# A change to a kernel

A Trainium2 kernel in raw Bass. Each change is traced through the code before it is run; then its result is given, and at the end why.

## The inputs

From the reference program:

~~~python
D_MODEL = 1024
BATCH = 1
SEQ = 1024
DEPTH = 1
MIX_WIDTH = D_MODEL
ATT_WIDTH = MIX_WIDTH // 2
POOL_WIDTH = MIX_WIDTH - ATT_WIDTH
HEAD_DIM = 64
N_Q_HEADS = ATT_WIDTH // HEAD_DIM
N_KV_HEADS = 2
Q_PER_KV = N_Q_HEADS // N_KV_HEADS
KV_WIDTH = N_KV_HEADS * HEAD_DIM
Q_BLOCK = 128
GRID_W = 64
AXIS_ROPE_DIM = HEAD_DIM // 2
ROPE_THETA = 10000.0
POOL_WINDOWS = (2, 4, 8, 16)
N_POOL_GROUPS = len(POOL_WINDOWS)
POOL_GROUP_DIM = POOL_WIDTH // N_POOL_GROUPS
IN_PROJ_WIDTH = ATT_WIDTH + 2 * KV_WIDTH + POOL_WIDTH
D_FF = 2816
CONV_W = 3
N_MOD = 6
EPS = 1e-6
CTX_LEN = 256
W_CONV = 512
W_FNO = 512
N_FGROUPS = 4
N_HEADS = 8
W_ATTN = N_HEADS * HEAD_DIM
WIN_H = 8
WIN_W = 16
Q_BLOCK_W = 16
K_BLOCK_W = 2 * WIN_W
N_BRANCH = 3
NEG_INF = -1e30
D_IN = 4 * W_CONV + 2 * W_FNO + 4 * W_ATTN + N_BRANCH * D_MODEL
KV_LO = 4 * W_CONV + 2 * W_FNO + W_ATTN
KV_HI = KV_LO + 2 * W_ATTN
_drawn_inputs = setup_inputs
def setup_inputs(seed=0):
    out = dict(first_inputs(seed))
    for name, value in second_inputs(seed + 1).items():
        if name != "x":
            out[name + "_2"] = value
    return out
def setup_inputs(seed=0):
    import zlib
    import numpy as np
    out = dict(_drawn_inputs(seed))
    spreads = {}
    factors = {'b_ada': 5.099,
     'norm1_g': 8.0,
     'q_norm_g': 8.0,
     'k_norm_g': 8.0,
     'pool_scale': 2.876,
     'norm2_g': 8.0,
     'conv_b': 8.0,
     'ctx_2': 6.136,
     'c_ctx_2': 2.859,
     'norm_g_2': 3.98,
     'b_ada_2': 8.0,
     'b_in_2': 8.0,
     'b_conv_2': 64.0,
     'rpb_2': 200.0}
    for name, (base, spread) in spreads.items():
        noise = np.random.default_rng([zlib.crc32(name.encode()), seed]).standard_normal(out[name].shape)
        drawn = base * np.exp(spread * noise) if base else spread * noise
        out[name] = __import__('jax').numpy.asarray(drawn.astype(out[name].dtype))
    for name, factor in factors.items():
        out[name] = (out[name] * factor).astype(out[name].dtype)
    return out
~~~

## The kernel

This version passes the check below. Parts that the changes do not touch are left out, as marked.

~~~python
import math
from contextlib import ExitStack, contextmanager
import numpy as np
import concourse.bass as bass
from concourse import mybir
F32 = mybir.dt.float32
F32R = mybir.dt.float32r
ACT = mybir.ActivationFunctionType
ALU = mybir.AluOpType
AX = mybir.AxisListType
P = 128
D = 1024
T = 1024
KD = D // P
TT = T // P
HALF = 512
# ... lines 17 to 26 left out
KH, KW, QW = 8, 32, 16
NLOC = 12 * KW
NB = GRID // QW
# ... lines 30 to 32 left out
KCS = [min(max(n * QW - 8, 0), GRID - KW) for n in range(NB)]
# ... lines 34 to 49 left out
IN_ORDER = ("k", "p0", "q0", "p1", "m0", "q1", "p2", "m1", "q2", "p3", "m2", "q3", "m3", "v")
MIX_AT = [IN_ORDER.index(f"m{g}") for g in range(4)]
POOL_AT = [IN_ORDER.index(f"p{g}") for g in range(4)]
TURN_AT = [IN_ORDER.index(name) for name in ("k", "q0", "q1", "q2", "q3")]
# ... lines 54 to 59 stand in the diff
_n = N_OUT1 + KD
for _g in GROUPS:
    N_UP.append(_n)
    N_DOWN.append(_n + 2 * _g)
# ... lines 64 to 66 left out
N_GF = N_F + 8
N_GC = N_GF + 16
N_A = N_GC + 16
N_GA = N_A + 16
# ... lines 71 to 77 stand in the diff
    NVEC += _w
_CONSTS = [("ident", 128), ("headmean", 128), ("rot", 128), ("headsel", 2), ("one", 1), ("eps", 1), ("zero", 1), ("edge", 64)]
CCOL, NCONST = {}, 0
for _name, _w in _CONSTS:
    CCOL[_name] = NCONST
    NCONST += _w
class Steps:
    def __init__(self, eng, sem):
        self.eng, self.sem, self.done, self.before = eng, sem, 0, 0
    def did(self, ins):
        ins.then_inc(self.sem, 1)
        self.done += 1
    def settle(self):
        self.eng.wait_ge(self.sem, self.before + self.done)
    @contextmanager
    def loop(self, count, each):
        first = self.done
# ... lines 95 to 97 left out
        assert self.done - first == each, (self.done - first, each)
        self.before, self.done = 0, first + count * each
def build(nc, A, out):
    ctx = ExitStack()
    with ctx:
        BASE = 16512
        def at(name, kb, shape, dt=F32):
            return nc.alloc_sbuf_tensor_at(name, shape, dt, offset=BASE + int(kb * 1024))
        def sem(name):
            return ctx.enter_context(nc.semaphore(name))
# ... lines 108 to 116 left out
        SQ = [at(f"SQ{s}", 64 + 4 * s, [P, T]) for s in range(2)]
# ... lines 118 to 121 left out
        C1B = at("C1B", 80, [P, D])
# ... lines 123 to 126 left out
        ADA1 = [at(f"ADA1{j}", 96 + 16 * j, [P, 4, D]) for j in range(4)]
        C1A = at("C1A", 188, [P, D])
        SQS = at("SQS", 72, [P, T])
        SQ1 = at("SQ1", 64, [P, KD, T])
        ADA2 = [at(f"ADA2{s}", kb, [P, 2, D]) for s, kb in enumerate((8, 152))]
        C2B = [at(f"C2B{v}", 120 + 4 * v, [P, D]) for v in range(2)]
# ... lines 133 to 171 left out
        S = at("S", 0, [P, KD, T])
# ... lines 173 to 176 left out
        ADA5 = at("ADA5", 108, [P, PER_CHUNK, D])
        JUNK = at("JUNK", 144, [P, D])
        C1D = at("C1D", 148, [P, D])
        C2D = [at(f"C2D{v}", 152 + 4 * v, [P, D]) for v in range(2)]
        ADA4 = [at(f"ADA4{s}", 32 + 16 * s, [P, 4, D]) for s in range(2)]
# ... lines 182 to 190 left out
        small = 200 + 1.5625 + 1.8125
        MOD1 = at("MOD1", small, [P, 48])
        MOD2 = at("MOD2", small + 0.1875, [P, 24, 2])
        A1 = at("A1", small + 0.375, [P, KD])
        A2 = at("A2", small + 0.40625, [P, KD])
        A3 = at("A3", small + 0.4375, [P, KD, 2])
        SD = at("SD", small + 0.59375, [P, TT])
        RS = at("RS", small + 0.625, [P, TT])
        QSD = at("QSD", small + 0.65625, [P, TT, NQ])
        RSN = at("RSN", small + 1.15625, [P, TT, NQ])
        NIL = at("NIL", small + 0.5625, [P, 1])
        RC2 = at("RC2", small + 0.5, [P, 2])
        SD2 = at("SD2", small + 0.53125, [P, 2])
        MX = at("MX", small + 1.40625, [P, 8])
        NBI = at("NBI", small + 1.4375, [P, 8])
        SUM = at("SUM", small + 1.46875, [P, 8])
# ... lines 207 to 212 stand in the diff
        def con(name, w, j=0):
            return CON[:, CCOL[name] + j:CCOL[name] + j + w]
        ident, one, eps, zero = con("ident", P), con("one", 1), con("eps", 1), con("zero", 1)
        acc = ctx.enter_context(nc.psum_tensor("acc", [P, 2, T], F32))
        turn = ctx.enter_context(nc.psum_tensor("turn", [P, T], F32))
        bank6 = ctx.enter_context(nc.psum_tensor("bank6", [P, HALF], F32))
        bank7 = ctx.enter_context(nc.psum_tensor("bank7", [P, HALF], F32))
        turns = [turn[:, 0:HALF], turn[:, HALF:], bank7[:, :]]
        consts_in, x_in, rope_in = sem("consts_in"), [sem(f"x_in{k}") for k in range(KD)], sem("rope_in")
        cond_in, cond_ready = sem("cond_in"), sem("cond_ready")
        ada1_in = [sem(f"ada1_in{k}") for k in range(KD)]
        ada2_in = [sem("ada2_in0"), sem("ada2_in1")]
        ada4_in, ada5_in = [sem("ada4_in0"), sem("ada4_in1")], sem("ada5_in")
        ada_used = sem("ada_used")
# ... lines 227 to 229 left out
        act_step, dve_step, pool_step = sem("act_step"), sem("dve_step"), sem("pool_step")
        sq_ready, sq_used = sem("sq_ready"), sem("sq_used")
        sd_ready, rs_ready, rb_done = sem("sd_ready"), sem("rs_ready"), sem("rb_done")
# ... lines 233 to 239 stand in the diff
        mixh_ready = sem("mixh_ready")
        kst_act, kst_dve = sem("kst_act"), sem("kst_dve")
        vt_done, vh_ready, vl_ready = sem("vt_done"), sem("vh_ready"), sem("vl_ready")
# ... lines 243 to 276 left out
        def _(sp):
            def load_w(n, slot, name, index, k, first=False):
                if not first:
# ... lines 280 to 284 left out
            sp.dma_start(VEC[:, :], A["vecs"]).then_inc(consts_in, 16)
            sp.dma_start(CON[:, :], A["consts"]).then_inc(consts_in, 16)
            sp.dma_start(C1A[:, :], A["conds"][0]).then_inc(cond_in, 16)
# ... lines 288 to 290 left out
            for k in range(KD):
                if k == 1:
                    for _ in range(2):
                        load_w(w8, w8, "w8", w8, KD, first=True)
                        w8 += 1
                sp.dma_start(ADA1[k // 2][:, 2 * (k % 2):2 * (k % 2) + 2, :], A["ada"][2 * k:2 * k + 2].rearrange("a p i -> p a i")
                             ).then_inc(ada1_in[k], 16)
# ... lines 298 to 300 left out
            sp.wait_ge(mods_ready, 2)
            sp.dma_start(COS[:, :], A["rope"][0]).then_inc(rope_in, 16)
            sp.dma_start(SIN[:, :], A["rope"][1]).then_inc(rope_in, 16)
            sp.wait_ge(mods_ready, 4)
            for v in range(2):
                sp.dma_start(C2B[v][:, :], A["conds"][1 + v]).then_inc(cond_in, 16)
            def load_ada2(h):
                if h >= 2:
                    sp.wait_ge(ada_used, 16 + 2 * h - 2)
                sp.dma_start(ADA2[h % 2][:, :, :], A["ada"][48 + 2 * h:50 + 2 * h].rearrange("a p i -> p a i")
# ... lines 311 to 313 left out
            sp.wait_ge(mods_ready, KD)
# ... lines 315 to 327 left out
            def load_ada4(j):
                if j >= 2:
                    sp.wait_ge(ada_used, 28 + 4 * (j - 1))
                i = ADA_LATE[4 * j]
                sp.dma_start(ADA4[j % 2][:, :, :], A["ada"][i:i + 4].rearrange("a p i -> p a i")).then_inc(ada4_in[j % 2], 16)
# ... lines 333 to 344 left out
            for g, gk in enumerate(GROUPS):
                for s in range(2):
                    load_w(N_UP[g] + s, s, "w8", w8 + s, KD)
                if g == 0:
# ... lines 349 to 351 left out
                    for c in range(4):
                        if c > 0:
                            for n in range(2, 6) if c == 1 else range(2 * c + 2, 2 * c + 4):
                                load_w(n + N_UP[0], n % 2, "w8", n + w8, KD)
                            sp.wait_ge(ada_used, 52 + PER_CHUNK * c)
# ... lines 357 to 368 left out
                name, first = ("w8", w8) if gk == KD else ("w6", 0)
# ... lines 370 to 434 left out
        def _(pool):
            steps = Steps(pool, pool_step)
            def split_w(n, slot, k, first=False):
                pool.wait_ge(w_in[slot], (n - slot) * 8 + 16)
                if not first:
                    pool.wait_ge(acc_done, n - 1)
                f, h = WF[slot][:, :, :].rearrange("p k n -> p (k n)"), WH[slot][:, :, :].rearrange("p k n -> p (k n)")
                pool.tensor_tensor(h[:, 0:FEW], f[:, 0:FEW], zero.to_broadcast([P, FEW]), ALU.add).then_inc(w_hi, 1)
                pool.tensor_scalar(h[:, FEW:k * P], f[:, FEW:k * P], 1.0, 1.0, ALU.mult, ALU.mult).then_inc(w_hi, 1)
# ... lines 444 to 446 left out
            pool.wait_ge(consts_in, 32)
            for n in range(N_OUT1 + 1):
                split_w(n, n % 2, 1 if n in MIXES else KD, first=n < 2)
            def stack_queries(it, s, step, done=None):
                if step == 0:
                    pool.wait_ge(qh_ready, it * 2 + (s + 1))
                    steps.did(pool.tensor_tensor(QL[:, :, :], QN[:, :, span(it * 256 + 128 * s)], QH[:, :, :].bitcast(F32),
                                                 ALU.subtract))
                else:
                    b = step - 1
                    steps.settle()
# ... lines 458 to 460 left out
                    pool.tensor_tensor(dst, QL[64 * b:64 * b + 64, :, :],
                                       zero[64 * b:64 * b + 64, :].unsqueeze(2).to_broadcast([HD, 4, P]), ALU.add
                                       ).then_inc(qst_pool, 1)
                    pool.wait_ge(qst_pool, it * 4 + (2 * s + b + 1))
            def normalise(it, u):
                pool.wait_ge(rc_ready, it * 16 + (u + 1))
                x, r = EX[u % 4], RC[:, u % 4:u % 4 + 1]
                pool.tensor_tensor(x[:, 0:FEW], x[:, 0:FEW], r.to_broadcast([P, FEW]), ALU.mult).then_inc(exn_ready, 1)
                pool.tensor_scalar(x[:, FEW:], x[:, FEW:], r, 1.0, ALU.mult, ALU.mult).then_inc(exn_ready, 1)
# ... lines 470 to 484 left out
            pool.tensor_tensor(NIL[:, :], zero, zero, ALU.add).then_inc(ml_ready, 1)
# ... lines 486 to 490 left out
            with steps.loop(3, 2) as it:
# ... lines 492 to 503 left out
            def normalise2(u0, u):
                pool.wait_ge(rc_ready, u0 + (64 + u + 1))
                x, r = EX2[u % 4], RC[:, u % 2:u % 2 + 1]
                pool.tensor_tensor(x[:, 0:FEW], x[:, 0:FEW], r.to_broadcast([P, FEW]), ALU.mult).then_inc(exn2_ready, 1)
                pool.tensor_scalar(x[:, FEW:], x[:, FEW:], r, 1.0, ALU.mult, ALU.mult).then_inc(exn2_ready, 1)
# ... lines 509 to 525 left out
        def _(pe):
            def context_gemm(context, slot, k_n=KD):
                for k in range(k_n):
                    for w, x in ((WH, HCH), (WH, HCL), (WL, HCH)):
# ... lines 530 to 535 stand in the diff
                    pe.wait_ge(acc_read, n)
                if context is not None:
                    context_gemm(context, 0)
                def products(k, s, w, x):
# ... lines 540 to 543 left out
                for k in range(KD - 1):
                    pe.wait_ge(hh_ready, q * KD + k + 1)
                    for s in range(2):
                        products(k, s, WH, HH)
                        products(k, s, WL, HH)
# ... lines 549 to 554 stand in the diff
                    products(KD - 1, s, WH, HH)
                    products(KD - 1, s, WL, HH)
                    products(KD - 1, s, WH, HL).then_inc(acc_done, 1)
            def halves_pair(n, q, context=None):
# ... lines 559 to 625 left out
            def stats(q, sums, h=None):
                pe.wait_ge(sq_summed, norm_step(q, h))
                for t in token_tiles(h):
                    mm = pe.matmul(bank6[:, t:t + 1], sums[:, P * t:P * t + P], one, start=True, stop=True)
# ... lines 630 to 635 left out
            pe.wait_ge(consts_in, 32)
            stats(0, SQ1[:, 0, :])
            spread_rs(0)
            def rotate(m):
# ... lines 640 to 643 left out
                else:
                    for t in range(TT):
                        mm = pe.matmul(bank6[:, 64 + t * NQ + 2 * (m - 1):64 + t * NQ + 2 * m],
                                       CV[n % 2][:, P * t:P * t + P], con("headsel", 2), start=True, stop=True)
                    mm.then_inc(qstat_done, 1)
                if m > 0:
                    pe.wait_ge(post_done, TURN_AT[m - 1] + 1)
                for c in range(2):
# ... lines 652 to 657 stand in the diff
                mm = pe.matmul(turn[:, HALF * c:HALF * c + HALF], con("headmean", P), CV[0][:, HALF * c:HALF * c + HALF],
                               start=True, stop=True)
            mm.then_inc(kms_done, 1)
            for n in range(2, N_OUT1 - 1):
# ... lines 662 to 708 left out
            def attend(it, last):
                def values(q, b):
# ... lines 711 to 713 left out
                    for k in range(TT):
                        if k % 4 == 0:
                            pe.wait_ge(ptl_ready, now + (2 + k // 4 + 1))
                        for x in (PTH, PTL):
                            mm = pe.matmul(bank6[:, P * c:P * c + 2 * P], VTOK[:, k, b % 2, :], x[:, k, c:c + 2, :],
# ... lines 719 to 739 left out
            pe.matmul(bank6[0:1, 0:1], one, one, start=True, stop=True).then_inc(pv_done, 2)
# ... lines 741 to 948 left out
            def channels(it):
# ... lines 950 to 955 left out
                pe.matmul(bank6[0:1, 0:P], FE[:, QT:QT + 1], COS_C, start=True, stop=True)
                pe.matmul(bank6[:, P:P + 1], COS_C, ALT[:, 2:3], start=True, stop=True).then_inc(chan_done, 1)
            def tokens(it):
                pe.wait_ge(vw_ready, it * 2 + 2)
                for i, bank in enumerate((bank7, bank7, bank6, bank6)):
# ... lines 961 to 994 left out
        def _(act):
            steps = Steps(act, act_step)
# ... lines 997 to 1006 left out
            def root(q, h=None):
                tiles = slice(0, TT) if h is None else slice(4 * h, 4 * h + 4)
                act.wait_ge(stat_done, norm_step(q, h))
                act.activation(SD[:, tiles], bank6[:, tiles], ACT.Sqrt, bias=eps, scale=1.0 / D).then_inc(sd_ready, 1)
# ... lines 1011 to 1023 left out
                            root(q, 1)
            act.wait_ge(cond_in, 16)
            act.activation(C1A[:, :], C1A[:, :], ACT.Silu).then_inc(cond_ready, 1)
            for k in range(KD):
# ... lines 1028 to 1033 stand in the diff
            for v in range(2):
                act.activation(C2B[v][:, :], C2B[v][:, :], ACT.Silu).then_inc(cond_ready, 1)
            modulate(0, lambda k: MOD1[:, k:k + 1], range(6, KD))
            def pool_first(g):
# ... lines 1038 to 1044 left out
            for n in range(N_OUT1 - 1):
# ... lines 1046 to 1050 left out
                if n == MIX_AT[3]:
                    act.activation(MH[:, KD - 1, :], src, ACT.Copy, scale=vec("pool_scale", 3)).then_inc(mixh_ready, 1)
                elif n in POOLS:
                    act.activation(EV[slot][:, :], src, ACT.Copy).then_inc(acc_read, 1)
                elif n in MIXES:
                    g = MIXES[n]
                    act.activation(EV[slot][:, :], src, ACT.Copy, scale=vec("pool_scale", g)).then_inc(acc_read, 1)
                    act.wait_ge(acc_read, n + 1)
                    act.activation(MH[:, 4 + g, :], EV[slot][:, :], ACT.Copy).then_inc(mixh_ready, 1)
                else:
# ... lines 1061 to 1063 left out
                    steps.did(act.activation(CV[slot][:, :], src, ACT.Square))
                    act.activation(EV[slot][:, :], src, ACT.Copy, scale=vec("k_norm_g" if n == 0 else "q_norm_g")
                                   ).then_inc(acc_read, 1)
                    act.wait_ge(acc_read, n + 1)
                    steps.settle()
# ... lines 1069 to 1075 left out
            act.activation(QSD[:, :, :], bank6[:, 64:64 + TT * NQ].rearrange("p (t h) -> p t h", h=NQ), ACT.Sqrt, bias=eps,
# ... lines 1077 to 1117 left out
            def other_parts(it, b):
                act.wait_ge(pv_done, it * 8 + (2 * b + 4))
                act.wait_ge(o_ready, it * 4 + (b + 1))
                act.activation(OTMP[0:64, :], bank6[64:128, :], ACT.Copy).then_inc(otmp_ready, 1)
# ... lines 1122 to 1129 left out
            act.activation(C1B[:, :], C1B[:, :], ACT.Silu).then_inc(cond_ready, 1)
# ... lines 1131 to 1156 left out
            for c in (C1D, *C2D):
                act.activation(c[:, :], c[:, :], ACT.Silu).then_inc(cond_ready, 1)
            def gated_chunk(g, it):
# ... lines 1160 to 1170 left out
                act.activation(EV[0][:, :], CV[0][:, :], ACT.Silu).then_inc(silu_done, 1)
                act.wait_ge(gated, it * 3 + (3 * f0 + 3))
                act.activation(GH[:, block_of(it), :], CV[0][:, :], ACT.Copy).then_inc(gh_ready, 1)
            for g, gk in enumerate(GROUPS):
# ... lines 1175 to 1178 left out
                if g == 2:
                    act.wait_ge(cstat_done, 1)
                    act.activation(SD2[:, :], bank6[:, 16:18], ACT.Sqrt, bias=eps, scale=1.0 / D).then_inc(csd_ready, 1)
# ... lines 1182 to 1199 left out
            def queries(p, src):
                for half in range(2):
                    dst = Q2[:, HALF * half:HALF * half + HALF].rearrange("p (n r c) -> p n r c", n=NB, c=QW)
                    ins = act.activation(dst, src[:, HALF * half:HALF * half + HALF].rearrange("p (r n c) -> p n r c", n=NB, c=QW),
                                         ACT.Identity, bias=column_at(BQ8, p), scale=-SCALE)
                ins.then_inc(acc_read, 1)
            def context_values(p, src):
                act.activation(VT2[:, NB * HALF:], src[:, 0:CTX], ACT.Identity, bias=b_in(p + 32)).then_inc(c2_read, 1)
            def local_values(p, src):
                v = src.rearrange("p (r c) -> p r c", c=GRID)
                for b in range(NB):
                    dst = VT2[:, HALF * b:HALF * b + HALF].rearrange("p (r c) -> p r c", c=KW)
                    ins = act.activation(dst, v[:, :, KCS[b]:KCS[b] + KW], ACT.Identity, bias=b_in(p + 32))
                ins.then_inc(acc_read, 1)
            def branch_gate(p, src):
                act.activation(CBF[:, block_of(p), :], src, ACT.Silu, bias=b_in(p + 36)).then_inc(acc_read, 1)
# ... lines 1216 to 1229 left out
            def turned_first(it, u):
# ... lines 1231 to 1233 left out
                act.activation(PT2[u % 2][:, 0:HALF], bank6[:, :], ACT.Copy).then_inc(pt2_ready, 1)
# ... lines 1235 to 1326 left out
            def channels(it):
# ... lines 1328 to 1330 left out
                act.activation(ALT[:, 3:4], bank6[:, P:P + 1], ACT.Copy).then_inc(vw_ready, 1)
            def tokens(it):
                act.wait_ge(seq_done, it + 1)
                act.activation(SB[:, :], bank6[:, :], ACT.Copy).then_inc(sb_ready, 1)
                act.wait_ge(y_ready, it * 2 + 3)
                act.activation(BRH[:, block_of(it), :], CV[1][:, :], ACT.Copy).then_inc(brh_ready, 1)
            def project(it):
# ... lines 1338 to 1347 left out
                act.activation(EV[1][:, :], acc[:, 1, :], ACT.Silu, bias=b_in(it + 20)).then_inc(acc_read, 1)
# ... lines 1349 to 1365 left out
            with act.Fori(0, 4) as it:
                n = it * 4 + N_A
                for j, (s, b0, fn) in enumerate(((0, 0, ACT.Identity), (1, 8, ACT.Identity), (0, 4, ACT.Identity),
                                                 (1, 12, ACT.Silu))):
# ... lines 1370 to 1378 left out
        def _(dve):
            steps = Steps(dve, dve_step)
            def link(ins):
                steps.did(ins)
                steps.settle()
# ... lines 1384 to 1387 left out
            def normed_chunk(q, k, scale):
                if k >= 3:
                    dve.wait_ge(hl_ready, q * KD + k - 2)
                dve.scalar_tensor_tensor(out=XN[k % 3][:, :], in0=XT[:, k, :], scalar=scale, in1=turn[:, :],
                                         op0=ALU.mult, op1=ALU.mult).then_inc(xn_ready, 1)
            def normed_second(q, k, shift):
                dve.wait_ge(hh_ready, q * KD + k + 1)
                dve.scalar_tensor_tensor(out=HL[:, k, :], in0=XN[k % 3][:, :], scalar=shift, in1=HH[:, k, :].bitcast(F32),
                                         op0=ALU.add, op1=ALU.subtract).then_inc(hl_ready, 1)
            def add_half(q, h, gate, stream):
                x = stream[:, KD - 1, HALVES[h]]
                dve.scalar_tensor_tensor(out=x, in0=acc[:, 1, HALVES[h]], scalar=gate(KD - 1), in1=x, op0=ALU.mult, op1=ALU.add
                                         ).then_inc(half_added, 1)
            def sum_half(q, h):
                dve.wait_ge(half_squared, 2 * (q - 1) + h + 1)
                dve.tensor_tensor(SQS[:, HALVES[h]], SQS[:, HALVES[h]], turn[:, HALVES[h]], ALU.add).then_inc(sq_summed, 1)
# ... lines 1404 to 1409 left out
            def normed_by_halves(q, n, gate, scale, shift):
                def first(h, k):
                    if k >= 3:
                        dve.wait_ge(hl_ready, chunk_base(q) + h * KD + k - 2)
                    dve.scalar_tensor_tensor(out=XN[k % 3][:, HALVES[h]], in0=XT[:, k, HALVES[h]], scalar=scale(k),
                                             in1=turn[:, HALVES[h]], op0=ALU.mult, op1=ALU.mult).then_inc(xn_ready, 1)
                def second(h, k):
                    dve.wait_ge(hh_ready, chunk_base(q) + h * KD + k + 1)
                    dve.scalar_tensor_tensor(out=HL[:, k, HALVES[h]], in0=XN[k % 3][:, HALVES[h]], scalar=shift(k),
                                             in1=HH[:, k, HALVES[h]].bitcast(F32), op0=ALU.add, op1=ALU.subtract
                                             ).then_inc(hl_ready, 1)
                for h in range(2):
                    dve.wait_ge(rb_done, norm_step(q, h))
                    for k in range(KD):
                        first(h, k)
                        if h == 0 and k == 0:
                            second_half(q, n, gate, XT)
                        if k > 0:
                            second(h, k - 1)
                        if h == 0 and k == 1:
                            sum_half(q, 1)
# ... lines 1431 to 1439 stand in the diff
                if k < KD - 1:
# ... lines 1441 to 1449 stand in the diff
            invert(0)
            first_products(1)
            for k in range(KD):
# ... lines 1453 to 1462 stand in the diff
                normed_chunk(0, k, A1[:, k:k + 1])
                if k > 0:
                    normed_second(0, k - 1, MOD1[:, k - 1:k])
            normed_second(0, KD - 1, MOD1[:, KD - 1:KD])
            dve.wait_ge(rope_in, 32)
            for b in (UP, *WINS):
                steps.did(dve.memset(b[:, 0:PAD], 0.0))
                steps.did(dve.memset(b[:, PAD + T:], 0.0))
            steps.settle()
            def rope(n, m):
                dst = KN[:, :] if m == 0 else QN[:, m - 1, :]
                e = EV[n % 2]
                steps.settle()
                if n > 0:
                    dve.wait_ge(post_done, n)
                if m == 0:
                    dve.wait_ge(ksd_ready, 1)
                    link(dve.reciprocal(CV[1][:, :], CV[1][:, :]))
                dve.wait_ge(acc_read, n + 1)
                steps.did(dve.tensor_tensor(ROPE1[:, :], e[:, :], COS[:, :], ALU.mult))
                dve.wait_ge(rot_done, m + 1)
                link(dve.tensor_tensor(ROPE2[:, :], turn[:, :], SIN[:, :], ALU.mult))
                if m == 0:
                    link(dve.tensor_tensor(ROPE1[:, :], ROPE1[:, :], ROPE2[:, :], ALU.add))
                    dve.tensor_tensor(dst, ROPE1[:, :], CV[1][:, :], ALU.mult).then_inc(post_done, 1)
                else:
                    dve.tensor_tensor(dst, ROPE1[:, :], ROPE2[:, :], ALU.add).then_inc(post_done, 1)
# ... lines 1490 to 1499 left out
            def windows(n, g):
# ... lines 1501 to 1508 left out
                link(dve.tensor_tensor(WINS[0][:, 1:T + 2 * PAD], UP[:, 1:T + 2 * PAD], UP[:, 0:T + 2 * PAD - 1], ALU.add))
                h = 1
                while 2 * h < w:
                    a, b = WINS[r], WINS[1 - r]
                    lo, hi = 2 * h, T + 2 * PAD - 2 * h + 1
                    link(dve.tensor_tensor(b[:, lo:hi], a[:, lo + h:hi + h], a[:, lo - h:hi - h], ALU.add))
# ... lines 1515 to 1517 left out
                steps.did(dve.tensor_tensor(win[:, PAD:PAD + 8], win[:, PAD:PAD + 8], edge[:, 0:8], ALU.mult))
                link(dve.tensor_tensor(win[:, PAD + T - 8:PAD + T], win[:, PAD + T - 8:PAD + T], edge[:, 8:16], ALU.mult))
                dve.scalar_tensor_tensor(out=UP[:, PAD:PAD + T], in0=win[:, PAD:PAD + T], scalar=1.0 / w, in1=UP[:, PAD:PAD + T],
                                         op0=ALU.mult, op1=ALU.subtract).then_inc(pooled, 1)
# ... lines 1522 to 1526 left out
            def modulation2(w, t, conds, junk):
                if t < 16:
                    link(dve.scalar_tensor_tensor(out=junk[:, :], in0=w, scalar=1.0, in1=conds[1][:, :], op0=ALU.mult, op1=ALU.mult,
                                                  accum_out=MOD2[:, t, 1:2]))
                modulation(w, conds[0], MOD2[:, t, 0:1])
            ada2_next = 0
            for n in range(N_OUT1 - 1):
# ... lines 1534 to 1545 left out
                elif n == MIX_AT[3]:
                    dve.wait_ge(mixh_ready, 4)
                    dve.scalar_tensor_tensor(out=ML[:, KD - 1, :], in0=acc[:, n % 2, :], scalar=vec("pool_scale", 3),
                                             in1=MH[:, KD - 1, :].bitcast(F32), op0=ALU.mult, op1=ALU.subtract
# ... lines 1550 to 1577 left out
            def gather_o(it, b):
# ... lines 1579 to 1585 left out
                dve.tensor_tensor(OT[64:128, 2 * g:2 * g + 2, :], o[:, :, 1, :], m[:, :, 1, :], ALU.add).then_inc(o_ready, 1)
# ... lines 1587 to 1609 left out
            dve.tensor_copy(MX[:, 6:7], eps).then_inc(mods_ready, 1)
            def residual_tiles(n0, gate, q=None, arrivals=None, stream=XT, before_last=None):
                def pair(it):
                    for s in range(2):
# ... lines 1614 to 1617 left out
                        dve.scalar_tensor_tensor(out=x, in0=acc[:, s, :], scalar=gate(it * 2 + s), in1=x,
                                                 op0=ALU.mult, op1=ALU.add).then_inc(acc_read, 1)
                        if q is not None and not (isinstance(it, int) and it == 0 and s == 0):
                            sum_squares(it * 2 + (s - 1), 1 - s)
                def sum_squares(k, slot):
                    dve.wait_ge(sq_ready, k + (square_base(q) + 1))
                    if isinstance(k, int) and k == 0:
                        ins = dve.tensor_copy(SQS[:, :], SQ[slot][:, :])
                    else:
                        dve.wait_ge(sq_used, k + square_base(q))
                        ins = dve.tensor_tensor(SQS[:, :], SQS[:, :], SQ[slot][:, :], ALU.add)
                    ins.then_inc(sq_used, 1)
# ... lines 1630 to 1655 left out
                            link(dve.tensor_tensor(MOD1[:, 16:24], MOD1[:, 16:24], vec("b_ada", 16, 8), ALU.add))
# ... lines 1657 to 1671 left out
                link(dve.tensor_tensor(MOD1[:, 24:40], MOD1[:, 24:40], vec("b_ada", 24, 16), ALU.add))
# ... lines 1673 to 1685 left out
            def gated_chunk(g, it):
# ... lines 1687 to 1694 left out
                dve.tensor_tensor(CV[0][:, :], EV[0][:, :], CV[1][:, :], ALU.mult).then_inc(gated, 1)
# ... lines 1696 to 1709 left out
                link(dve.tensor_tensor(MOD1[:, 40:48], MOD1[:, 40:48], vec("b_ada", 40, 8), ALU.add))
# ... lines 1711 to 1804 left out
            def fold(it):
# ... lines 1806 to 1816 left out
                steps.settle()
                pairs = F4[:, 0, :].rearrange("p (t a) -> p a t", a=2)
                link(dve.tensor_reduce(ALT[:, 0:2], pairs, AX.X, ALU.add))
                dve.scalar_tensor_tensor(out=ALT[:, 2:3], in0=ALT[:, 0:1], scalar=FE[:, QT:QT + 1], in1=ALT[:, 1:2],
                                         op0=ALU.add, op1=ALU.subtract).then_inc(fold_ready, 1)
            def unfold(it):
                dve.wait_ge(sb_ready, it + 1)
                y = CV[0]
                dve.tensor_tensor(y[:, 0:HALF].rearrange("p (m a) -> p a m", a=2), bank7[:, :].rearrange("p (a m) -> p a m", a=2),
                                  SB[:, :].rearrange("p (a m) -> p a m", a=2), ALU.subtract)
                dve.tensor_tensor(y[:, HALF + 1:T:2], bank7[:, HALF - 1:QT - 1:-1], SB[:, HALF - 1:QT - 1:-1], ALU.add)
                dve.tensor_tensor(y[:, HALF + 2:T:2], bank7[:, QT - 1:0:-1], SB[:, QT - 1:0:-1], ALU.add).then_inc(y_ready, 1)
                steps.did(dve.tensor_copy(y[:, HALF:HALF + 1], ALT[:, 3:4]))
                dve.wait_ge(y_ready, it * 2 + 2)
                steps.settle()
                dve.wait_ge(acc_read, it * 2 + (N_F + 2))
                dve.tensor_tensor(CV[1][:, :], y[:, :], EV[1][:, :], ALU.mult).then_inc(y_ready, 1)
# ... lines 1834 to 1838 left out
            with steps.loop(3, 10) as it:
# ... lines 1840 to 1842 left out
            with dve.Fori(0, KD) as it:
                dve.wait_ge(acc_read, it * 2 + (N_GF + 2))
                dve.tensor_tensor(S[:, bass.ds(it, 1), :], EV[0][:, :], EV[1][:, :], ALU.mult).then_inc(post_done, 2)
            def gates(n0, last=False):
                with steps.loop(KD, 1) as it:
                    s = S[:, bass.ds(it, 1), :]
                    dve.wait_ge(acc_read, it * 2 + (n0 + 2))
                    link(dve.tensor_tensor(CV[0][:, :], EV[0][:, :], EV[1][:, :], ALU.mult))
                    if last:
                        dve.tensor_tensor(s, s, CV[0][:, :], ALU.add).then_inc(sums_ready, 1)
# ... lines 1853 to 1855 left out
                    else:
                        dve.tensor_tensor(s, s, CV[0][:, :], ALU.add).then_inc(post_done, 2)
# ... lines 1858 to 1860 left out
            with steps.loop(4, 5) as it:
                n = it * 4 + N_A
                dve.wait_ge(acc_read, n + 2)
                dve.tensor_tensor(CV[1][:, :], EV[0][:, :], EV[1][:, :], ALU.mult).then_inc(post_done, 2)
                dve.wait_ge(post_done, n + 2)
                def tap(i):
                    return vec("w_conv_2", it + 4 * i)
                link(dve.tensor_scalar(CV[0][:, :], CV[1][:, :], tap(1), vec("b_conv_2", it), ALU.mult, ALU.add))
                link(dve.scalar_tensor_tensor(out=CV[0][:, 1:T], in0=CV[1][:, 0:T - 1], scalar=tap(0), in1=CV[0][:, 1:T],
                                              op0=ALU.mult, op1=ALU.add))
                link(dve.scalar_tensor_tensor(out=CV[0][:, 0:T - 1], in0=CV[1][:, 1:T], scalar=tap(2), in1=CV[0][:, 0:T - 1],
                                              op0=ALU.mult, op1=ALU.add))
                dve.wait_ge(acc_read, n + 3)
                link(dve.tensor_tensor(CV[0][:, :], CV[0][:, :], EV[0][:, :], ALU.mult))
                dve.tensor_copy(MX[:, 6:7], eps).then_inc(post_done, 1)
                dve.wait_ge(acc_read, n + 4)
                dve.tensor_tensor(CV[0][:, :], CV[0][:, :], EV[1][:, :], ALU.mult).then_inc(y_ready, 1)
                dve.wait_ge(brh_ready, it + 5)
                steps.did(dve.tensor_tensor(BRL[:, bass.ds(it, 1), :], CV[0][:, :], BRH[:, bass.ds(it, 1), :].bitcast(F32),
                                            ALU.subtract))
                steps.settle()
# ... lines 1882 to 1888 left out
            for h, half in enumerate(HALVES):
                dve.wait_ge(rb_done, norm_step(3, h))
                for k in range(KD):
                    dve.scalar_tensor_tensor(out=XT2[:, k, half], in0=XT2[:, k, half], scalar=vec("final_g_2", k),
                                             in1=turn[:, half], op0=ALU.mult, op1=ALU.mult).then_inc(out_ready, 1)
# ... lines 1894 to 1899 left out
def tiles_of(w):
    i, o = w.shape
    return np.ascontiguousarray(w.reshape(i // P, P, o // P, P).transpose(2, 1, 0, 3)).reshape(o // P, P, -1)
def cols_of(v):
    return np.asarray(v).reshape(-1, P).T
def layout(x):
    f = {k: np.asarray(v) for k, v in x.items()}
    vec = {
        "b_ada": cols_of(f["b_ada"]), "norm1_g": cols_of(f["norm1_g"]), "pool_scale": cols_of(f["pool_scale"]),
        "norm2_g": cols_of(f["norm2_g"]), "conv_w": cols_of(f["conv_w"]), "conv_b": cols_of(f["conv_b"]),
# ... lines 1910 to 1916 stand in the diff
    place = {"k": 4, "v": 5, **{f"q{i}": i for i in range(4)}, **{f"p{g}": 6 + g for g in range(4)}}
    stream = [tin[[place[name] for name in IN_ORDER if name in place]], tiles_of(f["w_out"][0])]
    w6, f0 = None, 0
    for gk in GROUPS:
        stream.append(np.stack([tup[f0:f0 + gk], tup[FC + f0:FC + f0 + gk]], axis=1).reshape(2 * gk, P, -1))
        down = tiles_of(w_down[f0 * P:(f0 + gk) * P])
# ... lines 1923 to 1927 left out
    w2 = tiles_of(f["w_in_2"][0])
    col = {name: o // P for name, o in (("a_x", 0), ("a_b", 512), ("a_c", 1024), ("a_z", 1536), ("f_u", 2048), ("f_z", 2560),
                                        ("q", 3072), ("k", 3584), ("v", 4096), ("c_z", 4608), ("g_a", 5120), ("g_f", 6144),
                                        ("g_c", 7168))}
    def in_turn(names, count):
        return w2[[col[name] + i for i in range(count) for name in names]]
    stream += [in_turn(("k", "q", "v", "c_z"), 4), in_turn(("f_u", "f_z"), 4), in_turn(("g_f",), 8), in_turn(("g_c",), 8),
# ... lines 1935 to 1941 stand in the diff
    r = np.arange(P)
    con[:, CCOL["headmean"]:CCOL["headmean"] + P] = (r[:, None] // HD == r[None, :] // HD) / HD
    rot = np.zeros((P, P))
    for i in range(P):
# ... lines 1946 to 1950 left out
    con[:, CCOL["headsel"]:CCOL["headsel"] + 2] = r[:, None] // HD == np.arange(2)[None, :]
    con[:, CCOL["one"]] = 1.0
    con[:, CCOL["eps"]] = EPS
    for g, w in enumerate(POOL_W):
        t = np.r_[0:8, T - 8:T]
        count = np.minimum(t + w // 2 - 1, T - 1) - np.maximum(t - w // 2, 0) + 1
        con[:, CCOL["edge"] + 16 * g:CCOL["edge"] + 16 * g + 16] = w / count
    inv = (1.0 / (10000.0 ** (np.arange(0, 32, 2, dtype=np.float32) / 32))).astype(np.float32)
    pos = np.stack([np.repeat(np.arange(ROWS), GRID), np.tile(np.arange(GRID), ROWS)]).astype(np.float32)
    d = r % HD
    ang = pos[d // 32] * inv[d % 16][:, None]
    rope = np.stack([np.cos(ang), np.sin(ang)]).astype(np.float32)
    query, key = np.arange(P), np.arange(NLOC)
    bias = np.full((NQ, P, 6, NLOC), NEG, np.float32)
    for half in range(2):
        qr, kr = 8 * half + query // QW, 4 * half + key // KW
        r0 = np.clip(qr - KH // 2, 0, ROWS - KH)
        row_ok = (kr[None] >= r0[:, None]) & (kr[None] < r0[:, None] + KH)
        for kind, b in enumerate((0, 1, 3)):
            qc, kc = QW * b + query % QW, KCS[b] + key % KW
            c0 = np.clip(qc - QW // 2, 0, GRID - QW)
            ok = row_ok & (kc[None] >= c0[:, None]) & (kc[None] < c0[:, None] + QW)
            dr = np.clip(kr[None] - qr[:, None] + KH - 1, 0, 2 * KH - 2)
            dc = np.clip(kc[None] - qc[:, None] + QW - 1, 0, 2 * QW - 2)
            bias[:, :, 3 * half + kind] = np.where(ok[None], f["rpb_2"][0][:, dr, dc], np.float32(NEG))
    t = np.arange(QT)
    angle = lambda m: 2 * np.pi / T * (np.outer(t, m) % T)
    ang_c = 2 * np.pi / P * (np.outer(r, r) % P)
    rows = lambda m: m.reshape(2, P, QT).transpose(1, 0, 2).reshape(P, -1)
    norm = 1.0 / math.sqrt(T * P)
    signs = 1.0 - 2.0 * (t % 2)
    sin_odd = np.sin(angle(2 * t + 1))
    sin_odd[0] = signs
    dft = np.concatenate([rows(np.cos(angle(2 * t))), rows(np.cos(angle(2 * t + 1))), rows(np.sin(angle(2 * t))), rows(sin_odd),
                          np.cos(ang_c) * norm, np.sin(ang_c) * norm, np.tile(signs, (P, 1))], axis=1).astype(np.float32)
    return {
        "ctxT": np.ascontiguousarray(f["ctx_2"][0].T).reshape(KD, P, CTX), "bias": bias, "dft": dft, "w4": w4,
        "xT": np.ascontiguousarray(f["x"][0].T).reshape(KD, P, T),
        "vecs": np.ascontiguousarray(np.concatenate([vec[n] for n, _ in _VECS], axis=1)),
        "consts": con, "rope": rope,
        "w8": np.concatenate(stream), "w6": w6, "w1": np.ascontiguousarray(f["w_pool"][0]),
        "ada": ada, "conds": conds,
    }
def kernel(**inputs):
# ... lines 1995 to 2003 left out
    return np.ascontiguousarray(r.results[0]["out_xT"].reshape(D, T).T).reshape(1, T, D)
~~~

## The check

Each version is built for the chip and then run in the instruction-level simulator with its race detector on. The run must end, and the outputs must be finite and agree with the reference within bounds. A version can fail by a data race, a semaphore race, a deadlock, NaN or inf, wrong values, a read of memory that it has not written, or a refusal by the build. The simulator fills memory that was never written with NaN and refuses most reads of bytes that still belong to an earlier tile.

## Change 1, to the kernel above

~~~diff
--- before.py
+++ after.py
@@ -54,6 +54,7 @@
 MIXES, POOLS = {n: g for g, n in enumerate(MIX_AT)}, {n: g for g, n in enumerate(POOL_AT)}
 TURNS = {n: m for m, n in enumerate(TURN_AT)}
 ADA_LATE, ADA_FFN, PER_CHUNK = list(range(16, 40)), [*range(40, 48), *range(60, 72)], 5
+ON_TENSOR = 2
 ADA2_AT = {0: 3, 3: 3, 5: 3, 7: 3}
 ADA2_BEHIND = {7: 3, 8: 4, 9: 5}
 N_UP, N_DOWN = [], []
@@ -71,7 +72,7 @@
 N_OUT2 = N_GA + 16
 _VECS = [("b_ada", 48), ("norm1_g", 8), ("pool_scale", 4), ("norm2_g", 8), ("conv_w", 132), ("conv_b", 44),
          ("b_ada_2", 24), ("norm_g_2", 8), ("b_in_2", 64), ("w_conv_2", 12), ("b_conv_2", 4), ("final_g_2", 8),
-         ("q_norm_g", 1), ("k_norm_g", 1)]
+         ("q_norm_g", 1), ("k_norm_g", 1), ("c", 8)]
 VCOL, NVEC = {}, 0
 for _name, _w in _VECS:
     VCOL[_name] = NVEC
@@ -207,6 +208,7 @@
         RC = at("RC", small + 1.5, [P, 8])
         DG = [at(f"DG{s}", small + 1.625 + 0.5 * s, [P, P]) for s in range(2)]
         BQ8 = at("BQ8", small + 1.53125, [P, 8])
+        CCOLS = at("CCOLS", small + 1.5625, [P, KD])
         def vec(name, j=0, w=1):
             c = VCOL[name] + j
             return VEC[:, c:c + w] if isinstance(j, int) else VEC[:, bass.ds(c, w)]
@@ -233,7 +235,7 @@
         xn_ready, hh_ready, hl_ready = sem("xn_ready"), sem("hh_ready"), sem("hl_ready")
         sq_summed, stat_done = sem("sq_summed"), sem("stat_done")
         half_done, half_added, half_squared = sem("half_done"), sem("half_added"), sem("half_squared")
-        mods_ready = sem("mods_ready")
+        mods_ready, ccols_ready, scale_done = sem("mods_ready"), sem("ccols_ready"), sem("scale_done")
         sqh_ready, qstat_done, rot_done, kms_done = sem("sqh_ready"), sem("qstat_done"), sem("rot_done"), sem("kms_done")
         ksd_ready, qsd_ready, pooled, plh_ready, pll_ready = (
             sem("ksd_ready"), sem("qsd_ready"), sem("pooled"), sem("plh_ready"), sem("pll_ready"))
@@ -530,6 +532,13 @@
                         mm = pe.matmul(context[:, 0:CTX], w[slot][:, k, :], x[:, k, :],
                                        start=(k == 0 and w is WH and x is HCH), stop=(k == k_n - 1 and w is WL))
                 mm.then_inc(c2_done, 1)
+            def scale_of(k):
+                pe.wait_ge(ada1_in[k], 16)
+                w = ADA1[k // 2][:, 2 * (k % 2) + 1, :]
+                for i in range(KD):
+                    mm = pe.matmul(bank7[:, k:k + 1], w[:, P * i:P * i + P], CCOLS[:, i:i + 1],
+                                   start=(i == 0), stop=(i == KD - 1))
+                mm.then_inc(scale_done, 1)
             def first_pair(n, q, context=None):
                 pe.wait_ge(w_split, n + 2)
                 if n >= 2:
@@ -549,6 +558,8 @@
                     pe.wait_ge(hl_ready, q * KD + k + 1)
                     for s in range(2):
                         products(k, s, WH, HL)
+                    if k + ON_TENSOR + 1 < KD:
+                        scale_of(k + ON_TENSOR + 1)
                 pe.wait_ge(hh_ready, q * KD + KD)
                 pe.wait_ge(hl_ready, q * KD + KD)
                 for s in range(2):
@@ -652,6 +663,8 @@
                     mm = pe.matmul(turn[:, HALF * c:HALF * c + HALF], con("rot", P), EV[n % 2][:, HALF * c:HALF * c + HALF],
                                    start=True, stop=True)
                 mm.then_inc(rot_done, 1)
+            pe.wait_ge(ccols_ready, 1)
+            scale_of(ON_TENSOR)
             first_pair(N_IN, 0)
             pe.wait_ge(sqh_ready, 1)
             for c in range(2):
@@ -1028,6 +1041,7 @@
                 act.wait_ge(x_in[k], 16)
                 act.activation(SQ1[:, k, :], XT[:, k, :], ACT.Square).then_inc(sq_ready, 1)
             act.wait_ge(consts_in, 32)
+            act.activation(CCOLS[:, :], vec("c", 0, KD), ACT.Silu).then_inc(ccols_ready, 1)
             root(0)
             modulate(0, lambda k: MOD1[:, k:k + 1], range(0, 6))
             act.wait_ge(cond_in, 48)
@@ -1431,9 +1445,9 @@
                         if h == 0 and k == 3:
                             invert(q, 1)
                     second(h, KD - 1)
-            def modulation(w, cond, out):
+            def modulation(w, cond, out, used=1):
                 ins = dve.scalar_tensor_tensor(out=w, in0=w, scalar=1.0, in1=cond[:, :], op0=ALU.mult, op1=ALU.mult, accum_out=out)
-                ins.then_inc(ada_used, 1)
+                ins.then_inc(ada_used, used)
             for k in range(1, KD):
                 dve.wait_ge(sq_ready, k + 1)
                 ins = dve.tensor_tensor(SQ1[:, 0, :], SQ1[:, 0, :], SQ1[:, k, :], ALU.add)
@@ -1441,9 +1455,15 @@
                     link(ins)
             ins.then_inc(sq_summed, 1)
             dve.tensor_copy(MX[:, 5:6], eps).then_inc(sq_used, KD)
+            dve.wait_ge(consts_in, 32)
+            steps.did(dve.tensor_scalar(MOD1[:, KD + ON_TENSOR:2 * KD], vec("b_ada", KD + ON_TENSOR, KD - ON_TENSOR), 1.0, None,
+                                        ALU.add))
             dve.wait_ge(cond_ready, 1)
             def first_products(k):
                 dve.wait_ge(ada1_in[k], 16)
+                if k >= ON_TENSOR:
+                    modulation(ADA1[k // 2][:, 2 * (k % 2), :], C1A, MOD1[:, k:k + 1], used=2)
+                    return
                 for b in range(2):
                     modulation(ADA1[k // 2][:, 2 * (k % 2) + b, :], C1A, MOD1[:, KD * b + k:KD * b + k + 1])
             first_products(0)
@@ -1453,10 +1473,17 @@
                 if k > 1:
                     first_products(k)
                 link(dve.tensor_copy(MX[:, 6:7], eps))
-                both, biases = MOD1[:, k:KD + k + 1:KD], vec("b_ada", 0, 2 * KD)[:, k:KD + k + 1:KD]
-                link(dve.tensor_tensor(both, both, biases, ALU.add))
-                dve.scalar_tensor_tensor(out=A1[:, k:k + 1], in0=MOD1[:, KD + k:KD + k + 1], scalar=1.0,
-                                         in1=vec("norm1_g", k), op0=ALU.add, op1=ALU.mult).then_inc(mods_ready, 1)
+                if k < ON_TENSOR:
+                    both, biases = MOD1[:, k:KD + k + 1:KD], vec("b_ada", 0, 2 * KD)[:, k:KD + k + 1:KD]
+                    link(dve.tensor_tensor(both, both, biases, ALU.add))
+                    dve.scalar_tensor_tensor(out=A1[:, k:k + 1], in0=MOD1[:, KD + k:KD + k + 1], scalar=1.0,
+                                             in1=vec("norm1_g", k), op0=ALU.add, op1=ALU.mult).then_inc(mods_ready, 1)
+                else:
+                    steps.did(dve.tensor_tensor(MOD1[:, k:k + 1], MOD1[:, k:k + 1], vec("b_ada", k), ALU.add))
+                    dve.wait_ge(scale_done, k - ON_TENSOR + 1)
+                    dve.scalar_tensor_tensor(out=A1[:, k:k + 1], in0=bank7[:, k:k + 1], scalar=MOD1[:, KD + k:KD + k + 1],
+                                             in1=vec("norm1_g", k), op0=ALU.add, op1=ALU.mult).then_inc(mods_ready, 1)
+                    steps.settle()
                 dve.wait_ge(mods_ready, k + 1)
                 if k == 0:
                     dve.wait_ge(rb_done, 1)
@@ -1910,7 +1937,7 @@
         "b_ada_2": cols_of(f["b_ada_2"]), "norm_g_2": cols_of(f["norm_g_2"]), "b_in_2": cols_of(f["b_in_2"]),
         "w_conv_2": cols_of(f["w_conv_2"]), "b_conv_2": cols_of(f["b_conv_2"]), "final_g_2": cols_of(f["final_g_2"]),
         "q_norm_g": np.concatenate([f["q_norm_g"][0]] * 2)[:, None],
-        "k_norm_g": np.concatenate([f["k_norm_g"][0]] * 2)[:, None],
+        "k_norm_g": np.concatenate([f["k_norm_g"][0]] * 2)[:, None], "c": cols_of(f["c"].reshape(-1)),
     }
     w_in, w_up, w_down = (f[k][0] for k in ("w_in", "w_up", "w_down"))
     tin, tup = tiles_of(w_in), tiles_of(w_up)
@@ -1935,7 +1962,9 @@
                in_turn(("a_x", "a_c", "a_b", "a_z"), 4), in_turn(("g_a",), 8), tiles_of(f["w_out_2"][0])]
     w4 = np.concatenate([tiles_of(f[name][0]) for name in ("w_br_f_2", "w_br_c_2", "w_br_a_2")])
     ada = np.concatenate([f["w_ada"][0].T, f["w_ada_2"][0].T]).reshape(72, P, D)
-    ada = ada[[c for k in range(KD) for c in (k, KD + k)] + list(range(2 * KD, 72))]
+    scale1 = tiles_of(f["w_ada"][0][:, D:2 * D])
+    first = [w for k in range(KD) for w in (ada[k], scale1[k] if k >= ON_TENSOR else ada[KD + k])]
+    ada = np.concatenate([np.stack(first), ada[2 * KD:]])
     conds = np.ascontiguousarray(np.stack([np.broadcast_to(f[k].reshape(1, D), (P, D)) for k in ("c", "c_2", "c_ctx_2")]))
     con = np.zeros((P, NCONST), np.float32)
     con[:, CCOL["ident"]:CCOL["ident"] + P] = np.eye(P)
~~~

### Trace

1. The hunks in order:
 - `ON_TENSOR = 2`: a new constant.
 - `_VECS` gains `("c", 8)`.
 - `CCOLS` [128, 8] is placed at `small + 1.5625`.
 - Semaphores `ccols_ready` and `scale_done` are added.
 - PE gains `scale_of(k)`: eight matmuls into `bank7[:, k:k+1]`, reading `ADA1` and `CCOLS`, then `scale_done` +1.
 - `first_pair` calls `scale_of(k + 3)` while that is below 8.
 - PE waits `ccols_ready` and runs `scale_of(2)` ahead of `first_pair(N_IN, 0)`.
 - ACT writes `CCOLS` by Silu.
 - DVE `modulation` takes `used`. `MOD1[:, 10:16]` is preset. `first_products` makes one product for k >= 2. `A1` reads `bank7` for k >= 2.
 - Host: `vecs` gains `c`, and the scale chunks of `ada` for k >= 2 come in `tiles_of` order.

2. Space. Old NVEC is 48+8+4+8+132+44+24+8+64+12+4+8+1+1 = 366, and the new one is 374, or 1496 bytes. The term 1.5625 KiB in `small` is 1600 bytes and fits it. The other term, 1.8125 KiB = 1856 bytes, fits CON's 453 columns, 1812 bytes. The lines placing VEC and CON are left out. `BQ8` ends at small + 1.5625, `CCOLS` ends at small + 1.59375, and `DG0` begins at small + 1.625. There is no overlap.

3. Host layout. `scale1[k][p, 128i + j]` is W[128i + p, D + 128k + j]. `cols_of(c)[p, i]` is c[128i + p]. The matmul sums over p, and the eight i accumulate with `start=(i == 0)`. Column k therefore holds silu(c) times the scale column, which is the wanted value. `first` interleaves shift and scale chunks as the old index list did, and 16 + 56 = 72 chunks remain.

4. Value of A1. The preset puts b_ada + 1.0 in `MOD1[:, 10:16]`. The new instruction gives (bank7 + (b + 1)) * norm1_g, equal to the old (scale + b + 1) * g. It has one PSUM tensor input, which VectorE may have. The fp32 matmul operands have the same kinds as those of `stats`.

5. Is the preset finished before it is used as a scalar? It is counted by `steps.did`, and `link(dve.tensor_copy(MX[:, 6:7], eps))` settles every earlier step. The bias add on `MOD1[:, k:k+1]` is settled before `normed_chunk`, hence before `normed_second` reads the shift.

6. Who writes `CCOLS` before PE reads it? ACT does, after `consts_in` 32, with `ccols_ready` +1, and PE waits for 1. ACT's printed waits ahead of it are input arrivals, so no cycle forms there.

7. `ada_used`: k = 0, 1 give 2 + 2 and k = 2..7 give 2 each, total 16, as before. DVE writes row 2(k%2) of `ADA1` in place while PE reads row 2(k%2)+1, so those are disjoint.

8. Are `ADA1` bytes overwritten while PE still reads? `C2B` at 120..128 lies on the second half of `ADA1[1]`, k = 3. SP waits `mods_ready` 4. The k = 3 increment comes from an instruction behind `dve.wait_ge(scale_done, 2)`, so `scale_of(3)` has ended. `mods_ready` 2 covers k = 0 and 1, which PE does not read. `ADA2[1]` at 152..160 lies on k = 7's rows. The call that loads it is left out, so nothing is claimed there.

9. Deadlock. DVE trip k waits `scale_done` k - 1, that is `scale_of(k)`. PE reaches it at loop index k - 3, needing `hl_ready` k - 2, the second part of chunk k - 3, made in DVE trip k - 2. For k = 3 that is trip 1 and for k = 7 it is trip 5, both earlier. The last call is `scale_of(7)` at index 4. No cycle.

10. Could `first_pair` run again with another q? Its waits are `q * KD + k + 1`, while the norms by halves count by `chunk_base(q) + h * KD` and have `halves_pair`. Its counts fit q = 0. Any other caller would be in lines that are not printed.

11. Is `bank7` ordered between PE and DVE? All columns 2..7 lie in one 2 KiB bank and every write covers all four quadrants. DVE trip 2 waits `scale_done` 1 and reads `bank7[:, 2:3]`. PE's next write is `scale_of(3)`, at index 0 after `hl_ready` 1. That increment comes from `normed_second(0, 0)` in DVE trip 1, before the trip 2 read. PE then waits only `ada1_in[3]`. It waits for nothing that follows DVE's read.

12. Middle trip, k = 4: DVE reads column 4 after `scale_done` 3. PE writes column 5 at index 2 after `hl_ready` 3, which `normed_second(0, 2)` gave in trip 3. Again the read in trip 4 has no edge to the write. For k = 6 the write of column 7 waits `hl_ready` 5, made in trip 5. For k = 7 no later `scale_of` exists. The pairs for k = 2..6 are all open.

13. Do disjoint columns excuse it? The Trainium skill's PSUM page says that two engines at one bank and quadrant collide even at different columns, and that a guard must be by bank rather than address. `start=True` clears bits only, so column k's data would survive; the hazard is the simultaneous access itself.

14. Can the times meet? After `hl_ready` k - 1, DVE does a 1024-element product, two small operations and then the read. PE does the HL products for two slots, then eight fp32 matmuls into `bank7`. Both take on the order of a microsecond, so an overlap is plausible whenever `ada1_in[k+1]` has arrived. The passing code shows contrasting care: `sum_half(q, 1)`, which releases the second statistics write to `bank6`, is issued after `rb_done` of the first half.

15. Weighing: values, space, counts and waits close. What remains is the PE write to `bank7` unordered with DVE's read of the same bank in trips 2 to 6. Expected is a PSUM bank conflict, first between `scale_of(3)` and the read of column 2. The uncertainty is whether the detector judges PSUM by bank or by byte; by byte the columns are disjoint and the version would pass.

Verdict before the run: it fails with a data race (chance of passing: 42 in 100).

### Result

The version failed with a data race.

~~~text
PsumBankConflict: PSUM bank conflict (core 0): DVE READ(bank7) and the earlier PE WRITE(bank7) both use PSUM bank 7, partitions 0-31, and nothing orders them: the earlier instruction is PE instruction #41 and engine DVE is only synchronized with PE instructions through #24.
Prior Instruction I-1906 :  PE Matmult out=[dt.float32@bank7_set+3:[[512, 128], [1, 1]]] in=[dt.float32@CCOLS_172_set+4:[[8, 128], [1, 1]], dt.float32@ADA11_74_set+3584:[[4096, 128], [1, 128]]] start_tensor_calc=False stop_tensor_calc=False tile_size=(128, 128) tile_position=(0, 0) 
Current Instruction I-9468 : DVE TensorScalarPtr wait:S[scale_done]>=1 out=[dt.float32@A1_155_set+2:[[8, 128], [1, 1]]] in=[dt.float32@bank7_set+2:[[512, 128], [1, 1]], dt.float32@MOD1_153_set+10:[[48, 128], [1, 1]], dt.float32@VEC_151_set+50:[[374, 128], [1, 1]]] op0=AluOpType.add reverse0=False op1=AluOpType.mult reverse1=False apply_transpose=False is_tensor_scalar_addr=False is_scalar_tensor_tensor=True is_tensor_tensor_scan=False negate_second_output=False  update:S[mods_ready]++1
~~~

## Trying a fix

Step 11 found this: `wait:S[scale_done]>=1` marks DVE's read of `bank7` column 2, and PE instruction #41, writing column 3, is the fifth matmul of `scale_of(3)`. DVE knows PE only through #24. PE must wait for the preceding column's read, counted by `mods_ready`.

~~~diff
--- before.py
+++ after.py
@@ -535,4 +535,6 @@
             def scale_of(k):
                 pe.wait_ge(ada1_in[k], 16)
+                if k > ON_TENSOR:
+                    pe.wait_ge(mods_ready, k)
                 w = ADA1[k // 2][:, 2 * (k % 2) + 1, :]
                 for i in range(KD):
~~~

The read of column k - 1 raises `mods_ready` to k, so each later `scale_of(k)` now follows it, for k = 3 to 7. DVE trip k - 1 needs only `scale_of(k - 1)`, which PE issued earlier, so no cycle appears. DVE waits for each count before the next increment, so no semaphore race arises. The remaining risk is a second fault in left-out lines, such as another user of `bank7` or of the `ADA1` bytes. Chance of passing: 85 in 100.

The patched version passed the check.

The run confirms that `pe.wait_ge(mods_ready, k)` orders each later column's write behind the previous read, and that no deadlock or second fault follows. The patched version was not run on a chip. The fault is cured, and the scale columns stay on PE. Given up is PE's freedom to start a column, and the products queued behind it, before that read. The read of column 7 needs no added wait: no `scale_of` follows it, and PE's work after the loop in `first_pair` stands behind `pe.wait_ge(hl_ready, q * KD + KD)`, whose last increment comes from a DVE instruction after that read.

## Why change 1 failed

The deciding rule is in the message and on the Trainium skill's PSUM page: two engines must be ordered per bank and quadrant, whatever the columns. Before the change these lines needed no such order: DVE made both products from SBUF and built `A1` from `MOD1`, so `bank7` had no part in them.

A chip would be harmed if the accesses met: by that page the collision raises an error and can corrupt the read. Whether they meet there is not run.

The trace in hindsight. Step 11 decided it, and step 13 brought the bank rule. The result settles step 15's doubt: the detector judges by bank, since columns 2 and 3 share no byte. Of the deciding steps, 11, 12 and 13 hold. Step 14's "on the order of a microsecond" was an estimate. Step 8 left the load of `ADA2[1]` open, and step 10 left open whether lines left out call `first_pair` again. The patched version keeps those lines.

To carry over. When two engines use one PSUM bank in the same 32-partition quadrant, even at different columns, check that every access of the one is ordered against every access of the other. Here, where PE fills successive columns of one bank while DVE reads earlier ones, each next write has to be ordered against the previous read; the patch makes it follow the end of that read. A semaphore from writer to reader covers only the other direction.
